# A change to a kernel

A Trainium2 kernel in raw Bass. Each change is traced through the code before it is run; then its result is given, and at the end why.

## The inputs

From the reference program:

~~~python
D_MODEL = 1024
BATCH = 1
SEQ = 512
DEPTH = 2
DEC_BATCH = 8
DEC_SEQ = 8
PAST_LEN = 2048
PAGE_SIZE = 128
N_MIXERS = 2
N_ATTN_LAYERS = (DEPTH + N_MIXERS - 1) // N_MIXERS
N_REC_LAYERS = DEPTH // N_MIXERS
N_HEADS = 16
QK_NOPE = 64
QK_ROPE = 32
V_HEAD = 64
Q_LORA = 512
KV_LORA = 256
ROPE_THETA = 10000.0
SOFTMAX_SCALE = (QK_NOPE + QK_ROPE) ** -0.5
Q_BLOCK = 128
LRU_WIDTH = D_MODEL
N_LRU_BLOCKS = 8
LRU_BLOCK = LRU_WIDTH // N_LRU_BLOCKS
LRU_C = 8.0
REC_CONV_W = 4
D_FF = 3 * D_MODEL
FFN_CONV_W = 3
EPS = 1e-6
kernel_name = "hybrid_mla_rglru_convffn_step"
~~~

The reference program's inputs, by name, type and shape:

~~~text
x_prompt: float32 [1, 512, 1024]
x_sample: float32 [8, 8, 1024]
cache_ckv: float32 [1, 160, 128, 256]
cache_krope: float32 [1, 160, 128, 32]
page_table: int32 [8, 16]
state_lru_h: float32 [1, 8, 1024]
state_lru_conv: float32 [1, 8, 3, 1024]
state_ffn_conv: float32 [2, 8, 2, 3072]
norm_mix: float32 [2, 1024]
norm_ffn: float32 [2, 1024]
attn_w_down: float32 [1, 1024, 800]
attn_g_q_lora: float32 [1, 512]
attn_w_uq: float32 [1, 512, 1536]
attn_g_kv_lora: float32 [1, 256]
attn_g_qn: float32 [1, 64]
attn_g_qr: float32 [1, 32]
attn_g_kn: float32 [1, 64]
attn_g_kr: float32 [1, 32]
attn_w_uk: float32 [1, 256, 16, 64]
attn_w_uv: float32 [1, 256, 16, 64]
attn_w_o: float32 [1, 1024, 1024]
rec_w_in: float32 [1, 1024, 2048]
rec_conv_w: float32 [1, 4, 1024]
rec_conv_b: float32 [1, 1024]
rec_w_a: float32 [1, 8, 128, 128]
rec_b_a: float32 [1, 8, 128]
rec_w_i: float32 [1, 8, 128, 128]
rec_b_i: float32 [1, 8, 128]
rec_lambda: float32 [1, 1024]
rec_w_out: float32 [1, 1024, 1024]
ffn_w_up: float32 [2, 1024, 6144]
ffn_conv_w: float32 [2, 3, 3072]
ffn_conv_b: float32 [2, 3072]
ffn_w_down: float32 [2, 3072, 1024]
~~~

## The kernel

This version passes the check below. Parts that the changes do not touch are left out, as marked.

~~~python
from contextlib import ExitStack
import concourse.bass as bass
from concourse import mybir
F32 = mybir.dt.float32
F32R = mybir.dt.float32r
I32 = mybir.dt.int32
BF16 = mybir.dt.bfloat16
ALU = mybir.AluOpType
ACT = mybir.ActivationFunctionType
AX = mybir.AxisListType
P = 128
D = 1024
DC = D // P
TP, NB, TS = 512, 8, 8
TN = NB * TS
T = TP + TN
HT = T // 2
NH, DN, DR, DV = 16, 64, 32, 64
QL, KL = 512, 256
HQ = NH * TS
PAGES, PAGE = 16, 128
SEQ_BLOCKS = PAGES + 1
FF = 3 * D
FC = FF // P
THIRDS, TF = 3, FC // 3
# ... lines 26 to 35 left out
DOWN0, UQ0, UK0, UV0, WO0 = 0, 7, 12, 15, 17
# ... lines 37 to 40 left out
AOFF = 23 - WO0
FFN0 = WO0 + 8
# ... lines 43 to 47 left out
RING, LEAD = 4, 2
R0, R1, XN, AP_ = 0, 9216, 17280, 26496
ARENA = 33920
A_UK, A_CKV, A_OT, A_V, A_QC, A_P = 0, 5120, 8576, 13184, XN, AP_
# ... lines 52 to 56 left out
def build(nc, I, O):
    with ExitStack() as ctx:
        def sb(name, shape, dt=F32):
            return ctx.enter_context(nc.sbuf_tensor(name, shape, dt))
        def sem(name):
            return ctx.enter_context(nc.semaphore(name))
        xT = sb("xT", [P, DC, T])
        raw_at = nc.sbuf_base
        raw = sb("raw", [P, RING, 1024])
        wlo = nc.alloc_sbuf_tensor_at("wlo", [P, RING, 1024], F32R, offset=raw_at)
        whi = sb("whi", [P, RING, 1024], F32R)
        cst = sb("cst", [P, C_ALL])
        arena_at = nc.sbuf_base
# ... lines 70 to 75 stand in the diff
        krw_rope = sb("krw_rope", [DR, T])
        pt = sb("pt", [1, NB * PAGES], I32)
        cols = sb("cols", [P, 32])
        mask16 = sb("mask16", [P, 2, P], BF16)
        ps = ctx.enter_context(nc.psum_tensor("ps", [P, 8, 512], F32))
        def area(off, *dims, dt=F32):
            n = 1
            for d in dims:
                n *= d
            if dt is F32:
                v = arena[:, off:off + n]
            else:
                v = nc.alloc_sbuf_tensor_at(f"split_{off}_{n}", [P, n], dt, offset=arena_at + 4 * off)[:]
            if len(dims) == 2:
                return v.rearrange("p (a b) -> p a b", a=dims[0])
            if len(dims) == 3:
                return v.rearrange("p (a b c) -> p a b c", a=dims[0], b=dims[1])
            if len(dims) == 4:
                return v.rearrange("p (a b c d) -> p a b c d", a=dims[0], b=dims[1], c=dims[2])
            return v
        def f32(v):
            return v.bitcast(F32)
# ... lines 98 to 107 left out
        nmask = cst[0:TN, C_NM:C_NM + TN]
        cosT = cst[:, C_COS:C_COS + T]
        sinT = cst[:, C_SIN:C_SIN + T]
        sq = [work[:, i * T:(i + 1) * T] for i in range(2)]
        rs = [work[:, (2 + i) * T:(3 + i) * T] for i in range(3)]
# ... lines 113 to 115 left out
        h_hi = area(R0, DC, T, dt=F32R)
        h_lo = area(R0 + DC * T, DC, T, dt=F32R)
        w_loaded = [sem(f"w_loaded{i}") for i in range(4)]
        w_hi, w_lo, w_used = sem("w_hi"), sem("w_lo"), sem("w_used")
        acc_free = [sem(f"acc_free{i}") for i in range(2)]
        block = ctx.enter_context(nc.Block())
        def load_tile(sp, t, src, it=0):
            if t >= RING:
                sp.wait_ge(w_used, t - RING + 1 + 4 * it)
            if t == UK0 + 1 + RING:
                sp.wait_ge(w_lo, UK0 + 2)
            sp.dma_start(raw[:, t % RING, :].rearrange("p (k n) -> p k n", n=P), src).then_inc(w_loaded[t % 4], 16)
        def split_hi(act, t, it=0):
            act.wait_ge(w_loaded[t % RING], loaded(t) + 16 * it)
            if t >= RING:
                act.wait_ge(w_used, t - RING + 1 + 4 * it)
            act.copy(whi[:, t % RING, :], raw[:, t % RING, :]).then_inc(w_hi, 1)
        def split_lo(pool, t, it=0):
            pool.wait_ge(w_hi, t + 1 + 4 * it)
            pool.tensor_tensor(wlo[:, t % RING, :], raw[:, t % RING, :], f32(whi[:, t % RING, :]),
                               ALU.subtract).then_inc(w_lo, 1)
        def product(pe, out, wh, wl, xh, xl, first, last):
            for o, a, b in zip(out, xh, xl):
                pe.matmul(o, wh, a, start=first, stop=False)
                pe.matmul(o, wh, b, start=False, stop=False)
            for o, a in zip(out, xh):
                mm = pe.matmul(o, wl, a, start=False, stop=last)
            return mm
# ... lines 144 to 147 left out
        def tile_product(pe, t, a, xh, xl, it=0, at=0, kn=8, ready=None, part=None):
            pe.wait_ge(w_lo, t + 1 + 4 * it)
            if a >= 2:
                pe.wait_ge(acc_free[a % 2], a // 2 + 2 * it)
            wh = whi[:, t % RING, :].rearrange("p (k n) -> p k n", n=P)
            wl = wlo[:, t % RING, :].rearrange("p (k n) -> p k n", n=P)
            for k in part or range(kn):
                if ready:
                    ready(k)
                mm = product(pe, acc(a % 2), wh[:, at + k, :], wl[:, at + k, :],
                             halves(xh[:, k, :]), halves(xl[:, k, :]), k == 0, k == kn - 1)
            return mm
        def ones_product(pe, bank, m, src, first=True, last=True, n=P):
# ... lines 161 to 180 left out
        def norm_high(act, i, c):
            act.activation(xn_hi[:, c, :], xT[:, c, :], ACT.Copy, scale=gain(i, c)).then_inc(n_hi, 1)
        def norm_chunk_act(act, i, c):
# ... lines 184 to 186 left out
            act.activation(sq[c % 2] if c else rs[1], xT[:, c, :], ACT.Square).then_inc(n_sq, 1)
        def norm_chunk_dve(dve, i, c):
            dve.wait_ge(n_hi, DC * i + c + 1)
            dve.scalar_tensor_tensor(out=xn_lo[:, c, :], in0=xT[:, c, :], scalar=gain(i, c),
                                     in1=f32(xn_hi[:, c, :]), op0=ALU.mult, op1=ALU.subtract).then_inc(n_lo, 1)
        def norm_add(pool, i, c):
            if c == 0:
                return
            pool.wait_ge(n_sq, DC * (i - 1) + c + 1)
            if c >= 2:
                pool.wait_ge(n_ac, (DC - 1) * (i - 1) + c - 1)
            pool.tensor_tensor(rs[1], rs[1], sq[c % 2], ALU.add).then_inc(n_ac, 1)
# ... lines 199 to 210 left out
        def add_x(dve, t, d, it=0):
            dve.wait_ge(w_used, t + 1 + 4 * it)
            v = xT[:, bass.ds(d, 1), :].rearrange("p a (b c) -> p (a b) c", b=2)
            dve.tensor_tensor(v, v, pair(t % 2), ALU.add).then_inc(acc_free[t % 2], 1)
        def x_added(eng, t, it=0):
            eng.wait_ge(acc_free[t % 2], (t + AOFF) // 2 + 1 + 2 * it)
        s_id, s_cst, s_nat, s_small = sem("s_id"), sem("s_cst"), sem("s_nat"), sem("s_small")
        s_x = [sem(f"s_x{i}") for i in range(5)]
# ... lines 219 to 226 left out
        def load_x(sp, i):
            if i < 4:
                sp.dma_start(xin[:, i, :], I["x_prompt"][0, i * P:(i + 1) * P, :]).then_inc(s_x[i], 16)
            else:
                sp.dma_start(xin[0:TN, 4, :], I["x_sample"].rearrange("b t d -> (b t) d")).then_inc(s_x[4], 16)
# ... lines 232 to 256 left out
        def transpose_inputs(pe):
# ... lines 258 to 263 left out
            for i in range(XTOK):
                n = P if i < 4 else TN
                pe.wait_ge(s_x[i], 16)
# ... lines 267 to 281 left out
        def input_squares(act):
            for i in range(XTOK):
                n = P if i < 4 else TN
                act.wait_ge(s_x[i], 16)
# ... lines 286 to 289 left out
        def input_root(act):
            act.wait_ge(n_ss, 1)
            act.activation(rs[0][:, 0:TP], ps[:, 6, :], ACT.Ln, bias=EPS, scale=1.0 / D)
            act.activation(rs[0][:, TP:T], ps[:, 7, 0:TN], ACT.Ln, bias=EPS, scale=1.0 / D).then_inc(n_ln, 1)
            act.wait_ge(n_ln, 1)
            act.activation(rs[0], rs[0], ACT.Exp, scale=-0.5).then_inc(n_rs, 1)
        def keep_inputs(dve):
            dve.wait_ge(rp_ps, 1)
            dve.tensor_copy(rpar[:].rearrange("p a b -> p (a b)"), ps[:, 4, 0:DC * R_ALL]).then_inc(rp_ev, 1)
            for i in range(XTOK):
# ... lines 300 to 304 left out
                dve.tensor_copy(xT[:, :, i * P:i * P + n], src).then_inc(xt_ev, 1)
# ... lines 306 to 329 left out
        d_f, d_hi, d_lo, d_ch = sem("d_f"), sem("d_hi"), sem("d_lo"), sem("d_ch")
# ... lines 331 to 345 left out
        def down_pe(pe):
            pe.wait_ge(rp_ev, 1)
            pe.wait_ge(xt_ev, XTOK)
            for t in range(7):
                tile_product(pe, t, t, xn_hi, xn_lo, ready=norm_ready(pe, 0) if t == 0 else None).then_inc(w_used, 1)
# ... lines 351 to 361 left out
        def rows_out(pe, a, blocks):
            pe.wait_ge(d_f, 6)
            pe.wait_ge(kr_ok, 1)
            pe.wait_ge(acc_free[a % 2], a // 2)
# ... lines 366 to 372 left out
        def down_high(act, c):
            act.wait_ge(d_f, c + 1)
            act.copy(cq_hi[:, c, :] if c < 4 else ckv_hi[:, c - 4, :], down_dst(c)).then_inc(d_hi, 1)
        def down_act(act):
            for t in range(7):
                split_hi(act, t + LEAD)
                act.wait_ge(acc_free[t % 2], t // 2 + 1)
# ... lines 380 to 399 left out
        def down_low(dve, c):
            dve.wait_ge(d_hi, c + 1)
            hi, lo = (cq_hi[:, c, :], cq_lo[:, c, :]) if c < 4 else (ckv_hi[:, c - 4, :], ckv_lo[:, c - 4, :])
            dve.tensor_tensor(lo, down_dst(c), f32(hi), ALU.subtract).then_inc(d_lo, 1)
        def down_evacuate(dve, t):
            dve.wait_ge(w_used, t + 1)
            if t < 6:
                dve.tensor_tensor(two(down_dst(t)), pair(t % 2), two(rs[0]), ALU.mult).then_inc(acc_free[t % 2], 1)
            else:
                dve.tensor_tensor(two(krw[0:DR, 0, :]), pair(0)[P - DR:P], two(rs[0])[P - DR:P], ALU.mult)\
                   .then_inc(acc_free[0], 1)
        def down_dve(dve):
# ... lines 412 to 417 left out
            dve.wait_ge(acc_free[0], 3)
            dve.wait_ge(acc_free[1], 2)
# ... lines 420 to 427 left out
            dve.wait_ge(acc_free[1], 3)
            dve.wait_ge(acc_free[0], 4)
# ... lines 430 to 438 left out
        def rope_key_turned(dve):
# ... lines 440 to 442 left out
            dve.tensor_tensor(krw_rope[:, :], krw[0:DR, 2, :], krw[0:DR, 3, :], ALU.add).then_inc(kr_ok, 1)
        def rows_kept(act, a, g):
            act.wait_ge(on_ps, g + 1)
            b = 2 * (a % 2)
            act.copy(onat[:, 2 * g:2 * g + 2, :], ps[:, b:b + 2, 0:KL + DR]).then_inc(acc_free[a % 2], 1)
        def down_store(sp):
            sp.wait_ge(acc_free[0], OUT_ACC[5] // 2 + 1)
            sp.dma_start(O["ckv_prompt"][0, 0].rearrange("(i p) c -> p i c", p=P), onat[:, 0:4, 0:KL]).then_inc(s_onat, 16)
# ... lines 451 to 453 left out
            sp.dma_start(O["ckv_sample"][0].rearrange("b t c -> (b t) c"), onat[0:TN, 4, 0:KL]).then_inc(s_onat, 16)
# ... lines 455 to 467 left out
        def load_uq(sp, t):
            sp.wait_ge(w_used, t - RING + 1)
            w = I["attn_w_uq"][0].rearrange("(k p) (h e) -> p k h e", p=P, e=DN + DR)
            for j in range(2):
                c = UQ_CHUNK[UQ_TILE.index(t) + j]
                for k in range(4):
                    dst = raw[:, t % 4, (4 * j + k) * P:(4 * j + k + 1) * P]
# ... lines 475 to 478 left out
                    sp.dma_start(dst.rearrange("p (h e) -> p h e", e=e), src).then_inc(w_loaded[t % 4], 16)
        def load_latent(sp, t, name, k):
            sp.wait_ge(w_used, t - RING + 1)
            if t - RING in (UK0, UK0 + 1):
                sp.wait_ge(w_lo, t - RING + 1)
            sp.dma_start(raw[:, t % RING, :], I[name][0, k * P:(k + 1) * P].rearrange("p h d -> p (h d)"))\
              .then_inc(w_loaded[t % RING], 16)
        def uk_high(act, k):
            t = UK0 + k
            act.wait_ge(w_loaded[t % RING], loaded(t))
            act.copy(uk[:, 0, k, 0:768], raw[:, t % RING, 0:768])
            act.copy(uk[:, 0, k, 896:1152], raw[:, t % RING, 768:1024]).then_inc(w_hi, 1)
        def uk_low(pool, k):
# ... lines 492 to 494 left out
            pool.tensor_tensor(uk[:, 1, k, 896:1152], raw[:, t % RING, 768:1024], f32(uk[:, 0, k, 896:1152]),
                               ALU.subtract).then_inc(w_lo, 1)
        def uk_turn(pe, k, a):
            t = UK0 + k
            pe.wait_ge(w_loaded[t % RING], loaded(t))
            pe.wait_ge(acc_free[a % 2], a // 2)
# ... lines 501 to 503 left out
            mm.then_inc(w_used, 1)
        def uk_turned(act, k, a):
            act.wait_ge(w_used, UK0 + k + 1)
# ... lines 507 to 509 left out
            act.copy(wukT[:, :, k * P:(k + 1) * P], ps[:, b:b + 2, :].rearrange("p a (j n) -> p (a j) n", n=P))\
               .then_inc(acc_free[a % 2], 1)
# ... lines 512 to 527 left out
        def uq_pe(pe):
            for p in range(12):
                mm = tile_product(pe, UQ_TILE[p], UQ_ACC[p], cq_hi, cq_lo, at=4 * (p % 2), kn=4,
                                  ready=(lambda k: pe.wait_ge(d_lo, k + 1)) if p == 0 else None)
                mm.then_inc(w_used if p % 2 else u_half, 1)
# ... lines 533 to 554 left out
        def uq_act(act):
            for p in range(12):
# ... lines 557 to 559 left out
                act.wait_ge(acc_free[a % 2], a // 2 + 1)
# ... lines 561 to 581 left out
        def uq_evacuate(dve, p):
            a = UQ_ACC[p]
            if p % 2:
                dve.wait_ge(w_used, UQ_TILE[p] + 1)
# ... lines 586 to 590 left out
            dve.tensor_copy(two(qraw[:, p % 2, :]), pair(a % 2)).then_inc(acc_free[a % 2], 1)
        def uq_finish(dve, p):
            c, a = UQ_CHUNK[p], UQ_ACC[p]
            dve.wait_ge(u_rs, p + 1)
            dve.wait_ge(acc_free[a % 2], a // 2 + 1)
# ... lines 596 to 648 left out
        def value_block(pe, i):
            if i == 0:
                pe.wait_ge(w_lo, UV0 + 2)
                pe.wait_ge(d_lo, 6)
                pe.wait_ge(acc_free[1], UK_ACC[10] // 2 + 1)
            elif i == 2:
                pe.wait_ge(acc_free[0], UQ_ACC[11] // 2 + 1)
# ... lines 656 to 682 left out
        def values_pe(pe):
# ... lines 684 to 694 left out
            pe.transpose(ps[0:n, 0, 0:P], ckv[:, 0, TP:T], ident).then_inc(w_used, 2)
            pe.transpose(ps[0:n, 0, P:2 * P], ckv[:, 1, TP:T], ident)
            pe.transpose(ps[0:n, 0, KL:KL + DR], krw_rope[:, TP:T], ident[0:DR, 0:DR]).then_inc(on_ps, 1)
            for j in range(4):
                absorbed(pe, j)
        def value_kept(eng, copy, i, s):
            eng.wait_ge(v_ps, i + 1)
            copy(vals[:, i // 2, (i % 2) * 512:(i % 2 + 1) * 512], ps[:, V_BANK[i], :]).then_inc(s, 1)
# ... lines 703 to 705 left out
        def values_dve(dve):
# ... lines 707 to 725 left out
            dve.tensor_copy(onat[0:TN, 4, :], ps[0:TN, 0, 0:KL + DR]).then_inc(on_ev, 1)
# ... lines 727 to 754 left out
        oT = area(A_OT, DC, T)
        k_mm, k_ev, k_sq, k_ss, k_ln, k_rs, k_cat, k_rope = (sem("k_mm"), sem("k_ev"), sem("k_sq"), sem("k_ss"),
                                                             sem("k_ln"), sem("k_rs"), sem("k_cat"), sem("k_rope"))
        p_s, p_max, p_exp, p_inv, p_ok, p_t, p_tev, p_o, p_oev, p_n, p_nev = (
            sem("p_s"), sem("p_max"), sem("p_exp"), sem("p_inv"), sem("p_ok"), sem("p_t"), sem("p_tev"),
            sem("p_o"), sem("p_oev"), sem("p_n"), sem("p_nev"))
        kflat = rs[2]
        UNITS = 4 * NH
        def key_pair(pe, j):
            if j >= 1:
                pe.wait_ge(k_ln, j)
            else:
                pe.wait_ge(w_lo, UK0 + 2)
# ... lines 768 to 819 left out
        def attend(pe, h):
            if h >= 2 and h % 2 == 0:
                pe.wait_ge(p_oev, h // 2)
# ... lines 823 to 850 left out
        def prompt_act(act):
            for u in range(UNITS + LAG):
# ... lines 853 to 864 left out
                if u >= LAG:
# ... lines 866 to 870 left out
                    act.copy(pT[:, h % 2, 0:qb + 1, qb * P:(qb + 1) * P],
                             ps[:, 2 + v % 2, 0:(qb + 1) * P].rearrange("p (k q) -> p k q", q=P)).then_inc(p_tev, 1)
        def prompt_dve(dve):
            for u in range(UNITS + 1):
# ... lines 875 to 890 left out
                if u < UNITS:
# ... lines 892 to 899 left out
                    if u == 32:
                        dve.memset(cpg[:, 0:PAGES, KL:KL + 1], 1.0).then_inc(s_init, 1)
            outputs(dve, 7)
        def outputs(dve, j):
# ... lines 904 to 906 left out
            dve.tensor_copy(oT[:, j, 0:TP], ps[:, 6, :]).then_inc(p_oev, 1)
        def new_block(dve, g):
            dve.wait_ge(p_n, 8 * g + 8)
            for b in range(NB):
                ins = dve.tensor_tensor(snew[0:TN, b, g * 64:(g + 1) * 64].rearrange("p (h t) -> p h t", h=8),
                                        ps[0:TN, 7, :].rearrange("p (h b t) -> p b h t", h=8, b=NB)[:, b],
                                        nmask[:, b * TS:(b + 1) * TS].unsqueeze(1).to_broadcast([TN, 8, TS]), ALU.add)
# ... lines 914 to 916 left out
        a_sb = [area(A_P + 2 * SEQ_BLOCKS * HQ + i * 512, 4, HQ) for i in range(2)]
        sqk = area(A_P + 2 * SEQ_BLOCKS * HQ + 1024, 2, 1024)
        ctxT = area(A_CKV, 2, NH, TN)
        ct_hi = area(A_CKV + 2048, 5, P, dt=F32R)
        ct_lo = area(A_CKV + 2048 + 5 * P, 5, P, dt=F32R)
        krp = sb("krp", [P, 8, DR])
# ... lines 923 to 932 stand in the diff
            return v[:, PARTS[c][0]:PARTS[c][-1] + 1, :]
        pg_in = [sem(f"pg_in{i}") for i in range(8)]
        kr_hi, kr_lo = sem("kr_hi"), sem("kr_lo")
        t_ps, t_hi, t_lo, kb_mm, kb_sq, a_ev, b_mm, sq_ok = (
            sem("t_ps"), sem("t_hi"), sem("t_lo"), sem("kb_mm"), sem("kb_sq"), sem("a_ev"), sem("b_mm"),
            sem("sq_ok"))
        g_ln, g_rs, g_s1, g_s = sem("g_ln"), sem("g_rs"), sem("g_s1"), sem("g_s")
        q_hi, q_lo = sem("q_hi"), sem("q_lo")
        x_max, x_mt, x_m, x_dg, x_mb, x_sub, x_exp, x_ctx, x_inv, x_cx, x_ct, x_cev = (
            sem("x_max"), sem("x_mt"), sem("x_m"), sem("x_dg"), sem("x_mb"), sem("x_sub"), sem("x_exp"),
            sem("x_ctx"), sem("x_inv"), sem("x_cx"), sem("x_ct"), sem("x_cev"))
# ... lines 944 to 946 left out
        def page_load(sp, b, par, i, free):
# ... lines 948 to 953 left out
            sp.dma_start(cpg[:, par * PAGES + i, 0:KL], src).then_inc(pg_in[i % 8], 16)
# ... lines 955 to 975 left out
        def page_products(pe, b, par, i):
            pe.wait_ge(t_lo, b * PAGES + i + 1)
            later = i >= 1 or not first(b)
            if i == 0:
                pe.wait_ge(q_hi, b + 1)
                pe.wait_ge(q_lo, b + 1)
            c0 = [0, 384, 768 if par else 896]
            for j in range(3):
                if later:
                    pe.wait_ge(kb_sq, 3 * (b * PAGES + i) - 2 + j)
                    if j == 2:
                        pe.wait_ge(a_ev, b * PAGES + i)
# ... lines 988 to 1001 left out
        def tail_pe(pe, b, par, i):
            if i == 3:
                pe.wait_ge(x_max, b + 1)
                pe.wait_ge(x_cev, b + 1)
                pe.transpose(ps[:, 7, 0:P], mx, ident).then_inc(x_mt, 1)
            if i == 5:
                pe.wait_ge(x_dg, b + 1)
                pe.matmul(ps[:, 7, P:2 * P], ones, dg, start=True, stop=True).then_inc(x_mb, 1)
            if 10 <= i <= 13:
                if i == 10:
                    pe.wait_ge(x_sub, 4 * b + 4)
                pe.wait_ge(x_exp, 4 * b + i - 9)
                for k in PARTS[i - 10]:
                    n = P if k < PAGES else TN
                    rhs = cpg[:, par * PAGES + k, 0:KL + 1] if k < PAGES else cnat[:, :]
                    mm = pe.matmul(ps[:, 7, 0:KL + 1], s_all[par][0:n, k, :], rhs, start=(k == 0),
                                   stop=(k == SEQ_BLOCKS - 1))
                if i == 13:
                    mm.then_inc(x_ctx, 1)
            if i == 15:
                pe.wait_ge(x_cx, b + 1)
                for k in range(2):
                    mm = pe.transpose(ps[:, 7, k * P:(k + 1) * P], cx[:, k * P:(k + 1) * P], ident)
                mm.then_inc(x_ct, 1)
        def seq_pe(pe, b, par, tail, last):
            for i in range(PAGES):
                if i < PAGES - 1:
                    turn(pe, b, par, i + 1)
                elif not last:
                    turn(pe, b + 1, 1 - par, 0)
                page_products(pe, b, par, i)
                if tail:
                    tail_pe(pe, b - 1, 1 - par, i)
        def hi_act(act, b, par, i):
# ... lines 1036 to 1038 left out
            n = 3 * P if i % 4 == 0 else KL
            if i % 4 == 0 and (i or not first(b)):
                act.wait_ge(kr_hi, b * PAGES + i)
            act.copy(ct_all(ct_hi, i), ps[:, 3 + i % 2, 0:n]).then_inc(t_hi, 1)
# ... lines 1043 to 1046 left out
            act.copy(krT[0:DR, i % 2, :], rope_rows(ct_hi, i))
            act.copy(krT[DR:2 * DR, i % 2, :], rope_rows(ct_hi, i)).then_inc(kr_hi, 1)
# ... lines 1049 to 1054 left out
        def query_act(act, b, par, first):
# ... lines 1056 to 1058 left out
            act.copy(qr_s[0:DR, par, :], rope)
            act.copy(qr_s[2 * DR:3 * DR, par, :], rope)
            c0 = 768 if par else 1152
            act.copy(uk[:, 0, :, c0:c0 + P], f32(qabs[0][:, :, bass.ds(b, 1), :]).rearrange("p k a q -> p k (a q)"))\
               .then_inc(q_hi, 1)
        def query_dve(dve, b, par, first):
# ... lines 1065 to 1068 left out
            c0 = 768 if par else 1152
            dve.tensor_copy(uk[:, 1, :, c0:c0 + P], f32(qabs[1][:, :, bass.ds(b, 1), :]).rearrange("p k a q -> p k (a q)"))
            dve.wait_ge(q_hi, b + 1)
            dve.tensor_tensor(qr_s[DR:2 * DR, par, :], snew[DN:DN + DR, bass.ds(b, 1), :].rearrange("p a q -> p (a q)"),
                              f32(qr_s[2 * DR:3 * DR, par, :]), ALU.subtract)
            dve.tensor_copy(s_all[par][0:TN, PAGES, :], snew[0:TN, bass.ds(b, 1), :].rearrange("p a q -> p (a q)"))\
# ... lines 1075 to 1080 stand in the diff
                    hi_act(act, b, par, i + 1)
                elif not last:
                    hi_act(act, b + 1, 1 - par, 0)
                for j in range(3):
                    act.wait_ge(kb_mm, 3 * (b * PAGES + i) + j + 1)
                    if j == 0 and (i >= 2 or not first(b)):
                        act.wait_ge(sq_ok, b * PAGES + i - 1)
                    if j < 2:
                        dst, src = sqk[:, i % 2, j * 384:(j + 1) * 384], ps[:, j, 0:384]
                    else:
                        dst, src = sqk[:, i % 2, 768:1024], ps[:, 2, P * par:P * par + 256]
                    act.activation(dst, src, ACT.Square).then_inc(kb_sq, 1)
# ... lines 1093 to 1100 left out
        def lo_dve(dve, b, par, i):
# ... lines 1102 to 1104 left out
            n = 3 * P if i % 4 == 0 else KL
            if i % 4 == 0 and (i or not first(b)):
                dve.wait_ge(kr_lo, b * PAGES + i)
            dve.tensor_tensor(ct_all(ct_lo, i), ps[:, 3 + i % 2, 0:n], f32(ct_all(ct_hi, i)), ALU.subtract).then_inc(t_lo, 1)
# ... lines 1109 to 1111 left out
        def group_dve(dve, b, par, g):
            n = b * 4 + g
            dve.wait_ge(g_rs, n + 1)
            dve.wait_ge(a_ev, b * PAGES + 4 * g + 4)
            dst = s_all[par][:, 4 * g:4 * g + 4, :].rearrange("p a (h t) -> p (a h) t", t=TS)
            dve.tensor_tensor(dst, a_sb[g % 2].rearrange("p a (h t) -> p (a h) t", t=TS),
# ... lines 1118 to 1121 left out
            dve.tensor_tensor(flat, flat, ps[:, 5 + g % 2, :], ALU.add).then_inc(g_s, 1)
            dve.wait_ge(g_s, n + 1)
            if g == 0:
                if not (isinstance(b, int) and b == 0):
                    dve.wait_ge(x_max, b)
                dve.tensor_tensor(run, flat[:, 0:2 * P], flat[:, 2 * P:4 * P], ALU.max).then_inc(x_run, 1)
            else:
                for k in range(2):
                    dve.wait_ge(x_run, b * 8 + 2 * g - 1 + k)
                    dve.tensor_tensor(run, run, flat[:, 2 * k * P:2 * (k + 1) * P], ALU.max).then_inc(x_run, 1)
        def tail_dve(dve, b, par, i):
            if i == 2:
                dve.wait_ge(x_run, 8 * b + 7)
                dve.tensor_tensor(mx, run[:, 0:P], run[:, P:2 * P], ALU.max).then_inc(x_run, 1)
                dve.wait_ge(x_run, 8 * b + 8)
                dve.wait_ge(q_lo, b + 1)
                dve.tensor_tensor(mx, mx, s_all[par][:, PAGES, :], ALU.max).then_inc(x_max, 1)
            if i == 4:
# ... lines 1140 to 1142 left out
                dve.tensor_scalar(dg, ident, cols[:, 12:13], None, ALU.mult).then_inc(x_dg, 1)
            if 6 <= i <= 9:
# ... lines 1145 to 1147 left out
                dve.tensor_tensor(v, v, ps[:, 7, P:2 * P].unsqueeze(1).to_broadcast([P, len(PARTS[i - 6]), HQ]),
                                  ALU.subtract).then_inc(x_sub, 1)
            if i == 14:
                dve.wait_ge(x_ctx, b + 1)
                dve.reciprocal(cols[:, 13:14], ps[:, 7, KL:KL + 1]).then_inc(x_inv, 1)
                dve.wait_ge(x_inv, b + 1)
                dve.tensor_scalar(cx, ps[:, 7, 0:KL], cols[:, 13:14], None, ALU.mult).then_inc(x_cx, 1)
            if i == 15:
# ... lines 1156 to 1159 left out
                ins.then_inc(x_cev, 1)
        def seq_dve(dve, b, par, tail, last):
            for i in range(PAGES):
                if i < PAGES - 1:
                    lo_dve(dve, b, par, i + 1)
                elif not last:
# ... lines 1166 to 1168 left out
                dve.wait_ge(kb_sq, 3 * n + 3)
                dve.tensor_copy(a_sb[(i // 4) % 2][:, i % 4, :], ps[:, 2, q0:q0 + HQ]).then_inc(a_ev, 1)
                dve.tensor_reduce(ssq[:, (i // 4) % 2, (i % 4) * NH:(i % 4 + 1) * NH],
                                  sqk[:, i % 2, :].rearrange("p (h e) -> p h e", e=DN), AX.X, ALU.add)\
# ... lines 1173 to 1180 left out
                if i == 14 and not last:
                    query_dve(dve, b + 1, 1 - par, isinstance(b, int) and b == 0)
        LAST = NB - 1
        def sample_pe(pe):
            turn(pe, 0, 0, 0)
            pe.wait_ge(p_oev, 8)
            pe.wait_ge(p_nev, 2)
            pe.wait_ge(s_init, 2)
            seq_pe(pe, 0, 0, False, False)
            for r in range(3):
# ... lines 1191 to 1208 stand in the diff
            act.wait_ge(qa_lo, 4)
            query_act(act, 0, 0, True)
            seq_act(act, 0, 0, False, False)
            with act.Fori(0, 3) as r:
                seq_act(act, r * 2 + 1, 1, True, False)
                seq_act(act, r * 2 + 2, 0, True, False)
            seq_act(act, LAST, 1, True, True)
# ... lines 1216 to 1228 stand in the diff
            lo_dve(dve, 0, 0, 0)
            dve.memset(s_all[0][TN:P, PAGES, :], NEG).then_inc(x_cev, 1)
            dve.memset(s_all[1][TN:P, PAGES, :], NEG)
            dve.memset(cpg[:, PAGES:2 * PAGES, KL:KL + 1], 1.0).then_inc(s_init, 1)
            query_dve(dve, 0, 0, True)
            seq_dve(dve, 0, 0, False, False)
            with dve.Fori(0, 3) as r:
                seq_dve(dve, r * 2 + 1, 1, True, False)
                seq_dve(dve, r * 2 + 2, 0, True, False)
            seq_dve(dve, LAST, 1, True, True)
            group_dve(dve, LAST, 1, 3)
# ... lines 1240 to 1251 stand in the diff
            for b in range(2):
                if b:
                    sp.wait_ge(s_init, 2)
                for i in range(PAGES):
                    page_load(sp, b, b % 2, i, False)
# ... lines 1257 to 1261 left out
            sp.dma_start(uv2, I["attn_w_uv"][0].rearrange("(k p) h d -> p k (h d)", p=P)).then_inc(s_uv, 16)
# ... lines 1263 to 1265 left out
        def proj_act(act, t0, i, split):
            for d in range(DC):
                if t0 + d + LEAD > split:
                    split_hi(act, t0 + d + LEAD)
                x_added(act, t0 + d)
                norm_chunk_act(act, i, d)
        def proj_dve(dve, t0, i):
            for d in range(DC):
                add_x(dve, t0 + d, d)
                x_added(dve, t0 + d)
                norm_chunk_dve(dve, i, d)
        def proj_pool(pool, t0, i):
            for d in range(DC):
# ... lines 1279 to 1287 stand in the diff
                    mm = tile_product(pe, OUT0 + d, OUT0 + d + AOFF, h_hi, h_lo, part=part,
                                      ready=(lambda k: pe.wait_ge(r_yl, k + 1)) if d == 0 else None)
                    if part[0]:
                        mm.then_inc(w_used, 1)
            states_pe(pe)
            for d in range(2, DC):
                tile_product(pe, OUT0 + d, OUT0 + d + AOFF, h_hi, h_lo).then_inc(w_used, 1)
        fnat = area(AP_, FF)
        frow = area(AP_, FF)
        FT = (FW - 1) * (1 + NB)
        ftail = snew[:].rearrange("p a b -> p (a b)")[:, 0:2 * FC * FT].rearrange("p (f t) -> p f t", f=FC)
        GB = TP + FW - 1
# ... lines 1300 to 1305 left out
        S = {k: sem(f"f_{k}") for k in ("nat", "par", "parev", "conv", "silu", "h", "ch", "tail", "tailev", "store")}
        def gate_out(dve, pr_, buf, pad, w):
            dve.tensor_tensor(buf[:, pad:pad + HT], ps[:, 2 * pr_, 0:HT], rs[0][:, 0:HT], ALU.mult)
            dve.tensor_tensor(buf[:, pad + HT:pad + TP], ps[:, 2 * pr_ + 1, 0:TP - HT], rs[0][:, HT:TP], ALU.mult)
            dst = buf[:, TP + pad:TP + pad + NB * w].rearrange("p (b t) -> p b t", t=w)[:, :, pad:pad + TS]
            return dve.tensor_tensor(dst, ps[:, 2 * pr_ + 1, TP - HT:HT].rearrange("p (b t) -> p b t", t=TS),
                                     rs[0][:, TP:T].rearrange("p (b t) -> p b t", t=TS), ALU.mult)
# ... lines 1313 to 1327 left out
        def ffn_pe(pe, l, t0, i):
            def up(s, r, first):
                for j in range(2):
                    t = t0 + 2 * j
                    it = s * 6 + r
                    tile_product(pe, t, t + AOFF, xn_hi, xn_lo, it,
                                 ready=norm_ready(pe, i) if first and j == 0 else None).then_inc(w_used, 1)
# ... lines 1335 to 1341 left out
                    tile_product(pe, t + 1, t + AOFF + 1, xn_hi, xn_lo, it).then_inc(w_used, 1)
            def down(s, r, j):
                t = t0 + 16 + j
                tile_product(pe, t, t + AOFF, h_hi, h_lo, s * 6 + r,
                             ready=(lambda k: pe.wait_ge(S["h"], l * FC + s * TF + k + 1)) if j == 0 else None)\
                    .then_inc(w_used, 1)
# ... lines 1348 to 1408 left out
        def ffn_dve(dve, l, t0, nxt):
# ... lines 1410 to 1415 left out
            def up(s, r):
                for j in range(2):
# ... lines 1418 to 1424 left out
                    dve.wait_ge(w_used, t + 1 + 4 * it)
                    gate_out(dve, t % 2, gb[:, j, :], FW - 1, SG).then_inc(acc_free[t % 2], 1)
                    dve.wait_ge(acc_free[t % 2], (t + AOFF) // 2 + 1 + 2 * it)
                    last = ftail[:, bass.ds(f, 1), l * FT:(l + 1) * FT].rearrange("p a b -> p (a b)")
# ... lines 1429 to 1436 left out
                    dve.scalar_tensor_tensor(out=cb[:, j, 0:CBN], in0=gb[:, j, 2:2 + CBN],
                                             scalar=par[:, F_CW + 2:F_CW + 3], in1=cb[:, j, 0:CBN],
                                             op0=ALU.mult, op1=ALU.add).then_inc(S["conv"], 1)
                    dve.wait_ge(S["silu"], F + 1)
                    dve.wait_ge(w_used, t + 2 + 4 * it)
# ... lines 1442 to 1444 left out
                    dve.tensor_tensor(hf[:, j, TP:T].rearrange("p (b t) -> p b t", t=TS),
                                      cb_new(j), ps[:, 2 * q + 1, TP - HT:HT].rearrange("p (b t) -> p b t", t=TS),
                                      ALU.mult).then_inc(acc_free[q], 1)
                    dve.wait_ge(acc_free[q], (t + 7) // 2 + 1 + 2 * it)
# ... lines 1449 to 1452 left out
                    dve.tensor_tensor(hl, hf[:, j, :], f32(hh), ALU.subtract).then_inc(S["h"], 1)
# ... lines 1454 to 1481 left out
        def tails_act(act, second):
            for c in range(4, FC // 4) if second else range(4):
                act.wait_ge(S["tail"], c + 1)
                act.copy(frow[0:2 * FT, c * 512:(c + 1) * 512], ps[0:2 * FT, 4 + c % 4, :]).then_inc(S["tailev"], 1)
# ... lines 1486 to 1570 left out
        def rec_pe(pe):
            for n in range(DC + 1):
                if n < DC:
                    t = xr_t(n)
                    tile_product(pe, t, t + AOFF, xn_hi, xn_lo, ready=norm_ready(pe, 2) if n == 0 else None)\
                        .then_inc(w_used, 1)
# ... lines 1577 to 1583 left out
                tile_product(pe, t, t + AOFF, xn_hi, xn_lo).then_inc(w_used, 1)
# ... lines 1585 to 1601 left out
        def rec_high(act, n):
            act.wait_ge(r_y, n + 1)
            act.copy(h_hi[:, n, :], yh).then_inc(r_yh, 1)
        def rec_low(dve, n):
            dve.wait_ge(r_yh, n + 1)
            dve.tensor_tensor(h_lo[:, n, :], yh, f32(h_hi[:, n, :]), ALU.subtract).then_inc(r_yl, 1)
        def rec_act(act):
            act.wait_ge(s_gw, 32)
            for g in range(2):
                act.copy(gw[:, g, 0, :, :].rearrange("p a b -> p (a b)"), gw_raw[:, g, :]).then_inc(res_h, 1)
            for n in range(DC + 1):
                if n < 2:
                    split_hi(act, xr_t(n) + LEAD)
                if n < DC:
# ... lines 1616 to 1618 left out
                    src, dst = prompt_new(xcv[:, n % 2, :], 0), xch[:, n % 2, :]
                    act.copy(dst[:, 0:TP], src[0])
                    act.copy(dst[:, TP:T].rearrange("p (b t) -> p b t", t=TS), src[1]).then_inc(r_hi, 1)
                if n >= 2:
                    rec_high(act, n - 2)
                if n:
                    rec_finish_act(act, n - 1)
                    t = gb_t(n - 1)
                    act.wait_ge(acc_free[t % 2], (t + AOFF) // 2 + 1)
# ... lines 1628 to 1630 left out
        def rec_finish_dve(dve, n, ch):
            dve.wait_ge(r_ti, n + 1)
            xp_, xs_ = prompt_new(xcv[:, n % 2, :], 0)
            new = lambda v: v[:, TP:T].rearrange("p (b t) -> p b t", t=TS)
# ... lines 1635 to 1637 left out
            dve.scalar_tensor_tensor(out=mm_, in0=mm_, scalar=1.0, in1=th, op0=ALU.add, op1=ALU.mult).then_inc(r_m, 1)
            t = gb_t(n)
            dve.wait_ge(w_used, t + 1)
            dve.tensor_tensor(two(gl[:, n % 2, :]), pair(t % 2), two(rs[0]), ALU.mult).then_inc(acc_free[t % 2], 1)
# ... lines 1642 to 1648 left out
            ch(dve.tensor_tensor_scan(mm_, aa, ri, 0.0, ALU.mult, ALU.add))
            dve.tensor_copy(hl[:, n, 0:1], mm_[:, TP - 1:TP])
            dve.tensor_copy(hl[:, n, 1:1 + NB].unsqueeze(2), new(mm_)[:, :, TS - 1:TS])
            dve.wait_ge(r_ge, n + 1)
            dve.tensor_tensor(yh, mm_, gl[:, n % 2, :], ALU.mult).then_inc(r_y, 1)
        def rec_dve(dve, ch):
            dve.memset(xrb[:, :, 0:XP], 0.0)
            for n in range(DC):
# ... lines 1657 to 1662 left out
                dve.wait_ge(w_used, t + 1)
                gate_out(dve, t % 2, buf, XP, XS).then_inc(acc_free[t % 2], 1)
                dve.wait_ge(acc_free[t % 2], (t + AOFF) // 2 + 1)
                dve.tensor_copy(hl[:, n, 1 + NB:1 + NB + XP], buf[:, TP:XW])
                dve.tensor_copy(hl[:, n, 1 + NB + XP:HL].rearrange("p (w b) -> p b w", b=NB),
                                buf[:, XW:XB].rearrange("p (b t) -> p b t", t=XS)[:, :, TS:XS])
                ch(dve.tensor_scalar(out, buf[:, 0:XC], rpar[:, n, R_CW:R_CW + 1], rpar[:, n, R_CB:R_CB + 1],
                                     ALU.mult, ALU.add))
                for k in range(1, RW):
                    ins = dve.scalar_tensor_tensor(out=out, in0=buf[:, k:k + XC],
                                                   scalar=rpar[:, n, R_CW + k:R_CW + k + 1], in1=out,
                                                   op0=ALU.mult, op1=ALU.add)
# ... lines 1675 to 1679 left out
                dve.tensor_tensor(lo[:, 0:TP], src[0], hi[:, 0:TP], ALU.subtract)
                new = lambda v: v[:, TP:T].rearrange("p (b t) -> p b t", t=TS)
                dve.tensor_tensor(new(lo), src[1], new(hi), ALU.subtract).then_inc(r_lo, 1)
# ... lines 1683 to 1689 left out
        def gw_pool(pool):
            for g in range(2):
                pool.wait_ge(res_h, g + 1)
                pool.tensor_tensor(gw[:, g, 1, :, :].rearrange("p a b -> p (a b)"), gw_raw[:, g, :],
                                   f32(gw[:, g, 0, :, :]).rearrange("p a b -> p (a b)"), ALU.subtract)\
# ... lines 1695 to 1702 left out
        def rec_store(sp):
            sp.wait_ge(rp_ev, 2)
            sp.dma_start(O["lru_h_prompt"][0], hn[0:1, :]).then_inc(s_onat, 16)
            sp.dma_start(O["lru_h_sample"][0], hn[1:1 + NB, :]).then_inc(s_onat, 16)
            sp.dma_start(O["lru_conv_prompt"][0, 0], hn[1 + NB:1 + NB + XP, :]).then_inc(s_onat, 16)
            for w in range(XP):
# ... lines 1709 to 1715 stand in the diff
            pe.wait_ge(acc_free[1 - last % 2], (last - 1) // 2 + 1)
            for i in range(5):
                n = P if i < 4 else TN
                b = 2 * (i % 2)
                if i >= 2:
                    pe.wait_ge(xt_ev, XTOK + i - 1)
                for c in range(DC):
                    mm = pe.transpose(ps[0:n, b + c // 4, (c % 4) * P:(c % 4 + 1) * P], xT[:, c, i * P:i * P + n], ident)
                mm.then_inc(xt_ps, 1)
        def out_dve(dve):
            for i in range(5):
                n = P if i < 4 else TN
# ... lines 1728 to 1734 stand in the diff
            for i in range(5):
# ... lines 1736 to 1742 stand in the diff
            load_x(sp, 0)
            load_x(sp, 1)
            load_tile(sp, 0, down_src(0))
            for i in range(2, XTOK):
                load_x(sp, i)
# ... lines 1748 to 1762 left out
            for d in range(4):
                load_tile(sp, WO0 + d, wo(d))
            down_store(sp)
            sample_sp(sp)
            for d in range(4, DC):
                load_tile(sp, WO0 + d, wo(d))
# ... lines 1769 to 1773 left out
                load_tile(sp, OUT0 + d, out(d))
                if d == 3:
                    rec_store(sp)
            sp.wait_ge(s_onat, 160)
            ffn_load(sp, 1, FFN1)
# ... lines 1779 to 1786 stand in the diff
                split_lo(pool, t)
            for k in range(2):
# ... lines 1789 to 1797 stand in the diff
                split_lo(pool, t)
            proj_pool(pool, OUT0, 3)
            ffn_pool(pool, FFN1, None)
        @block.scalar
        def _(act):
            act.preload_act_table_set("natural_log_exp_and_others")
            load_rows(act)
            input_squares(act)
            split_hi(act, 0)
            act.wait_ge(rp_ev, 1)
            act.wait_ge(xt_ev, XTOK)
            for c in range(DC):
                norm_high(act, 0, c)
                if c == 4:
                    split_hi(act, 1)
            input_root(act)
            down_act(act)
            decay_act(act)
            uq_act(act)
# ... lines 1817 to 1823 stand in the diff
            ffn_act(act, 1, FFN1, 3, None)
        @block.vector
        def _(dve):
            ch = Chain(dve, d_ch)
            keep_inputs(dve)
            down_dve(dve)
            uq_dve(dve)
# ... lines 1831 to 1837 stand in the diff
            states_dve(dve)
            proj_dve(dve, OUT0, 3)
            ffn_dve(dve, 1, FFN1, None)
            out_dve(dve)
        @block.tensor
        def _(pe):
# ... lines 1844 to 1860 left out
_OUTS = [("y_prompt", (1, TP, D)), ("y_sample", (NB, TS, D)), ("ckv_prompt", (1, 1, TP, KL)),
         ("krope_prompt", (1, 1, TP, DR)), ("ckv_sample", (1, NB, TS, KL)), ("krope_sample", (1, NB, TS, DR)),
# ... lines 1863 to 1865 left out
def constants():
# ... lines 1867 to 1878 left out
    j = np.arange(TN)
    ok = (j[:, None] // TS == j[None, :] // TS) & (j[:, None] <= j[None, :])
    c[:TN, C_NM:C_NM + TN] = np.where(ok, 0.0, NEG)
    pos = np.concatenate([np.arange(TP), PAGES * PAGE + np.arange(TN) % TS]).astype(np.float32)
# ... lines 1883 to 1893 left out
    arrays, I, O = {}, {}, {}
# ... lines 1895 to 1897 left out
        I[name] = nc.dram_tensor(f"in_{name}", a.shape, _mybir.dt.from_np(a.dtype), kind="ExternalInput").ap()
# ... lines 1899 to 1903 left out
~~~

## The check

Each version is built for the chip and then run in the instruction-level simulator with its race detector on. The run must end, and the outputs must be finite and agree with the reference within bounds. A version can fail by a data race, a semaphore race, a deadlock, NaN or inf, wrong values, a read of memory that it has not written, or a refusal by the build. The simulator fills memory that was never written with NaN and refuses most reads of bytes that still belong to an earlier tile.

## Change 1, to the kernel above

~~~diff
--- before.py
+++ after.py
@@ -70,6 +70,7 @@
         arena = sb("arena", [P, ARENA])
         rpar = sb("rpar", [P, DC, R_ALL])
         smallg = sb("smallg", [P, 12])
+        work_at = (nc.sbuf_base + 31) // 32 * 32
         work = sb("work", [P, 5 * T])
         snew = sb("snew", [P, NB, HQ])
         cnat = sb("cnat", [TN, KL + 1])
@@ -923,10 +924,10 @@
         krT = sb("krT", [3 * DR, 2, P], F32R)
         qr_s = sb("qr_s", [3 * DR, 2, HQ], F32R)
         ssq = sb("ssq", [P, 2, 4 * NH])
-        cx = area(A_V, KL)
-        mx = area(A_V + 256, P)
-        dg = area(A_V + 384, P)
-        run = area(A_V + 512, 2 * P)
+        cx = work[:, 0:KL]
+        mx = work[:, 256:256 + P]
+        dg = work[:, 384:384 + P]
+        run = work[:, 512:512 + 2 * P]
         x_run = sem("x_run")
         PARTS = [range(0, 5), range(5, 9), range(9, 13), range(13, SEQ_BLOCKS)]
         def part(v, c):
@@ -1075,6 +1076,11 @@
                .then_inc(q_lo, 1)
         def seq_act(act, b, par, tail, last):
             for i in range(PAGES):
+                if last and i % 2 and i < 8:
+                    if i == 1:
+                        act.wait_ge(q_hi, NB)
+                        act.wait_ge(q_lo, NB)
+                    split_hi(act, WO0 + i // 2)
                 if i == 8 and not last:
                     query_act(act, b + 1, 1 - par, isinstance(b, int) and b == 0)
                 if i < PAGES - 1:
@@ -1191,18 +1197,68 @@
                 seq_pe(pe, r * 2 + 1, 1, True, False)
                 seq_pe(pe, r * 2 + 2, 0, True, False)
             seq_pe(pe, LAST, 1, True, True)
-            for i in range(PAGES):
+            wo_prompt(pe, 0, range(DC))
+            tail_pe(pe, LAST, 1, 3)
+            wo_prompt(pe, 1, range(4))
+            tail_pe(pe, LAST, 1, 5)
+            wo_prompt(pe, 1, range(4, DC))
+            for i in range(9, 14):
                 tail_pe(pe, LAST, 1, i)
+            wo_prompt(pe, 2, range(4))
+            tail_pe(pe, LAST, 1, 15)
+            wo_prompt(pe, 2, range(4, 6))
             pe.wait_ge(s_uv, 16)
             pe.wait_ge(x_cev, NB + 1)
             for h in range(NH):
                 r = slice(DV * (h % 2), DV * (h % 2) + DV)
                 for k in range(2):
-                    mm = pe.matmul(ps[r, 0, (h // 2) * TN:(h // 2 + 1) * TN], uv2[:, k, h * DV:(h + 1) * DV],
+                    mm = pe.matmul(ps[r, 6, (h // 2) * TN:(h // 2 + 1) * TN], uv2[:, k, h * DV:(h + 1) * DV],
                                    ctxT[:, k, h, :], start=(k == 0), stop=(k == 1))
             mm.then_inc(o_mm, 1)
+            wo_prompt(pe, 2, range(6, DC))
+        WO_EARLY = 3
+        op_hi = area(A_V, DC, TP, dt=F32R)
+        op_lo = area(A_OT, DC, T, dt=F32R)
+        os_hi = nc.alloc_sbuf_tensor_at("os_hi", [P, DC, TN], F32R, offset=work_at + 4 * 4 * T)
+        os_lo = nc.alloc_sbuf_tensor_at("os_lo", [P, DC, TN], F32R, offset=work_at + 4 * 2 * T)
+        o_pl = sem("o_pl")
+        def wo_tile(t):
+            return (whi[:, t % RING, :].rearrange("p (k n) -> p k n", n=P),
+                    wlo[:, t % RING, :].rearrange("p (k n) -> p k n", n=P))
+        def wo_bank(d):
+            return (2, 0, 3, 1)[d % 4]
+        def wo_out(d):
+            return ps[:, wo_bank(d), :], ps[:, 4 + d % 4, 0:TN]
+        def wo_prompt(pe, d, ks):
+            if ks[0] == 0:
+                pe.wait_ge(w_lo, WO0 + d + 1)
+                if d == 0:
+                    pe.wait_ge(o_pl, 2 * DC)
+                    pe.wait_ge(kb_sq, 3 * PAGES * NB)
+                    pe.wait_ge(a_ev, PAGES * NB)
+            wh, wl = wo_tile(WO0 + d)
+            for k in ks:
+                product(pe, [wo_out(d)[0]], wh[:, k, :], wl[:, k, :], [op_hi[:, k, :]], [op_lo[:, k, 0:TP]],
+                        k == 0, k == DC - 1)
+        def wo_sample(pe, d):
+            wh, wl = wo_tile(WO0 + d)
+            for k in range(DC):
+                mm = product(pe, [wo_out(d)[1]], wh[:, k, :], wl[:, k, :], [os_hi[:, k, :]], [os_lo[:, k, :]],
+                             k == 0, k == DC - 1)
+            return mm
+        def wo_prompt_pool(pool):
+            pool.wait_ge(p_oev, DC)
+            for c in range(DC):
+                pool.tensor_copy(op_hi[:, c, :], oT[:, c, 0:TP]).then_inc(o_pl, 1)
+                pool.wait_ge(o_pl, 2 * c + 1)
+                pool.tensor_tensor(op_lo[:, c, 0:TP], oT[:, c, 0:TP], f32(op_hi[:, c, :]), ALU.subtract).then_inc(o_pl, 1)
+        def wo_add(dve, d):
+            t = WO0 + d
+            dve.wait_ge(w_used, t + 1)
+            main, new = wo_out(d)
+            dve.tensor_tensor(xT[:, d, 0:TP], xT[:, d, 0:TP], main, ALU.add)
+            dve.tensor_tensor(xT[:, d, TP:T], xT[:, d, TP:T], new, ALU.add).then_inc(acc_free[t % 2], 1)
         uv2 = area(A_UK, 2, D)
-        o_hi, o_lo = h_hi, h_lo
         o_mm, o_ev = sem("o_mm"), sem("o_ev")
         def sample_act(act):
             hi_act(act, 0, 0, 0)
@@ -1216,13 +1272,8 @@
             group_act(act, LAST, 3)
             for c in range(4):
                 part_exp(act, LAST, 1, c)
-            for d in range(LEAD):
-                split_hi(act, WO0 + d)
-            act.wait_ge(x_cev, NB + 1)
-            for c in range(DC):
-                if c == 0:
-                    act.wait_ge(o_ev, 1)
-                act.copy(o_hi[:, c, :], oT[:, c, :]).then_inc(d_hi, 1)
+            act.wait_ge(o_ev, 1)
+            act.copy(os_hi[:], oT[:, :, TP:T]).then_inc(d_hi, 1)
         def sample_dve(dve):
             dve.wait_ge(p_tev, UNITS)
             dve.wait_ge(p_o, NH)
@@ -1240,12 +1291,9 @@
             for i in range(PAGES):
                 tail_dve(dve, LAST, 1, i)
             dve.wait_ge(o_mm, 1)
-            dve.tensor_copy(oT[:, :, TP:T], ps[:, 0, :].rearrange("p (c t) -> p c t", c=DC)).then_inc(o_ev, 1)
-            for c in range(DC):
-                dve.wait_ge(d_hi, c + 7)
-                if c >= DC - 2:
-                    dve.wait_ge(d_lo, c + 1)
-                dve.tensor_tensor(o_lo[:, c, :], oT[:, c, :], f32(o_hi[:, c, :]), ALU.subtract).then_inc(d_lo, 1)
+            dve.tensor_copy(oT[:, :, TP:T], ps[:, 6, :].rearrange("p (c t) -> p c t", c=DC)).then_inc(o_ev, 1)
+            dve.wait_ge(d_hi, 7)
+            dve.tensor_tensor(os_lo[:], oT[:, :, TP:T], f32(os_hi[:]), ALU.subtract).then_inc(d_lo, 1)
         def sample_sp(sp):
             sp.wait_ge(s_small, 16 * SMALL_DMAS)
             sp.wait_ge(p_n, 8)
@@ -1279,9 +1327,14 @@
                 split_lo(pool, t0 + d + LEAD)
                 norm_add(pool, i, d)
         def attention_out_pe(pe):
+            pe.wait_ge(d_lo, 7)
             for d in range(DC):
-                tile_product(pe, WO0 + d, WO0 + d + AOFF, o_hi, o_lo,
-                             ready=(lambda k: pe.wait_ge(d_lo, k + 7)) if d == 0 else None).then_inc(w_used, 1)
+                if d >= WO_EARLY:
+                    t = WO0 + d
+                    if d >= 4:
+                        pe.wait_ge(acc_free[t % 2], (t + AOFF) // 2 - 1)
+                    wo_prompt(pe, d, range(DC))
+                wo_sample(pe, d).then_inc(w_used, 1)
         def rec_out_pe(pe):
             for part in (range(DC - 1), range(DC - 1, DC)):
                 for d in range(2):
@@ -1709,7 +1762,6 @@
                 row = 1 + NB + XP + w * NB
                 sp.dma_start(O["lru_conv_sample"][0, :, w, :], hn[row:row + NB, :]).then_inc(s_onat, 16)
         yn = area(R1, 2, D)
-        s_y = [sem("s_y0"), sem("s_y1")]
         def out_pe(pe):
             last = TILES - 1 + AOFF
             pe.wait_ge(acc_free[last % 2], last // 2 + 1)
@@ -1728,7 +1780,7 @@
                 b = 2 * (i % 2)
                 dve.wait_ge(xt_ps, XTOK + i + 1)
                 if i >= 2:
-                    dve.wait_ge(s_y[i % 2], 16 * (i // 2))
+                    dve.wait_ge(s_x[i % 2], 16 + 16 * (i // 2))
                 dve.tensor_copy(yn[0:n, i % 2, :].rearrange("p (a b) -> p a b", a=2), ps[0:n, b:b + 2, :])\
                    .then_inc(xt_ev, 1)
         def out_store(sp):
@@ -1736,7 +1788,7 @@
                 n = P if i < 4 else TN
                 sp.wait_ge(xt_ev, XTOK + i + 1)
                 dst = O["y_prompt"][0, i * P:(i + 1) * P, :] if i < 4 else O["y_sample"].rearrange("b t d -> (b t) d")
-                sp.dma_start(dst, yn[0:n, i % 2, :]).then_inc(s_y[i % 2], 16)
+                sp.dma_start(dst, yn[0:n, i % 2, :]).then_inc(s_x[i % 2], 16)
         @block.sync
         def _(sp):
             sp.dma_start(cst[:, 0:2 * P], I["consts"][:, 0:2 * P]).then_inc(s_id, 16)
@@ -1779,8 +1831,8 @@
             ffn_store(sp)
             out_store(sp)
             sp.wait_ge(S["store"], 96)
-            sp.wait_ge(s_y[0], 48)
-            sp.wait_ge(s_y[1], 32)
+            sp.wait_ge(s_x[0], 64)
+            sp.wait_ge(s_x[1], 48)
         @block.gpsimd
         def _(pool):
             for t in range(UK0):
@@ -1789,9 +1841,13 @@
                 uk_low(pool, k)
             for t in range(UQ_TILE[11], WO0):
                 split_lo(pool, t)
-            for d in range(LEAD):
+            wo_prompt_pool(pool)
+            for d in range(4):
                 split_lo(pool, WO0 + d)
-            proj_pool(pool, WO0, 1)
+            for d in range(DC):
+                if d >= 4 - LEAD:
+                    split_lo(pool, WO0 + d + LEAD)
+                norm_add(pool, 1, d)
             ffn_pool(pool, FFN0, 2)
             gw_pool(pool)
             for t in range(REC0 + LEAD, OUT0 + LEAD):
@@ -1817,7 +1873,7 @@
             values_act(act)
             prompt_act(act)
             sample_act(act)
-            proj_act(act, WO0, 1, WO0 + LEAD - 1)
+            proj_act(act, WO0, 1, WO0 + 3)
             ffn_act(act, 0, FFN0, 1, 2)
             rec_act(act)
             proj_act(act, OUT0, 3, OUT0 + LEAD)
@@ -1831,7 +1887,10 @@
             values_dve(dve)
             prompt_dve(dve)
             sample_dve(dve)
-            proj_dve(dve, WO0, 1)
+            for d in range(DC):
+                wo_add(dve, d)
+                x_added(dve, WO0 + d)
+                norm_chunk_dve(dve, 1, d)
             decay_dve(dve, ch)
             ffn_dve(dve, 0, FFN0, 2)
             rec_dve(dve, ch)
~~~

### Trace

1. Hunks in order.
 - `work_at` records the address of `work`.
 - `cx`, `mx`, `dg`, `run` move from A_V to `work[:, 0:768]`.
 - `seq_act` gains `split_hi(WO0..WO0+3)` at i = 1, 3, 5, 7 of the last sequence.
 - `sample_pe` interleaves `wo_prompt` with the last tail, and the value product moves from bank 0 to bank 6.
 - New views: `op_hi`, `op_lo` (arena), `os_hi`, `os_lo` (in `work`). New semaphore `o_pl`, new helpers.
 - `sample_act` and `sample_dve` split only the 64 sample columns, so `d_hi` and `d_lo` each reach 7.
 - `attention_out_pe` finishes d = 3..7 and does the sample part.
 - `s_y` becomes `s_x[0..1]`.
 - Pool gets `wo_prompt_pool` and four early `split_lo`; `proj_act` split bound becomes WO0+3; DVE uses `wo_add`.

2. Arena bytes. T = 576.
 - `op_hi` covers 13184 + 8·512 = 17280, which is exactly XN. `op_lo` covers 8576..13184, the same floats as `oT`.
 - Does anything live in A_V during the sample phase? `vals` did, and the four small buffers have left. Pool starts with `pool.wait_ge(p_oev, DC)`. The eighth `p_oev` comes from `outputs(dve, 7)`, which evacuates the last head pair, so the reads of `vals` are over.
 - The declaration of `vals` is left out, so whether a generated view name repeats cannot be read.

3. In-place low half. `op_lo[:, c, 0:TP] = oT - op_hi` writes over its own input element for element; `pool.wait_ge(o_pl, 2 * c + 1)` orders the copy first. DVE later writes only `oT[:, :, TP:T]`, disjoint bytes. `o_pl` ends at 16, and PE waits `2 * DC` = 16. The outputs are F32R in SBUF, legal for Pool.

4. `work` layout.
 - sq[0] is 0..576, sq[1] to 1152, rs[0] to 1728, rs[1] to 2304, rs[2] to 2880.
 - The small buffers sit in sq[0] and sq[1]. `os_lo` takes 512 floats from 1152 (rs[0]); `os_hi` takes 512 from 2304 (rs[2]), inside 2880.
 - `smallg` is 48 bytes, which explains the rounding to 32. Without padding, a shift of up to 28 bytes would still fit in the 64 spare floats.
 - Who used sq before `run` is written? `sample_dve` opens with waits for `p_tev` UNITS and `p_o` NH, after the prompt's ACT and PE work.
 - Who writes sq next? `norm_chunk_act` writes after `x_added`, hence after `w_used`, which follows the last tail on PE. rs[1] is disjoint from `os_lo` and `os_hi`; rs[0] is the norm result, formed only after all eight chunks.

5. Early splits.
 - t = 17..20 use slots 1, 2, 3, 0 and wait for `w_used` 14..17; the value tiles raise it to 17 with `then_inc(w_used, 2)`.
 - Could whi hold something still read? The new wait names `q_hi` and `q_lo` at NB, protecting the readers of `qabs`. `query_act` for b = 7 is issued at i = 8 of b = 6 and `query_dve` at i = 14, so both counts reach 8 without needing sequence 7's ACT work. No cycle arises.
 - The placement of `qabs` is left out. The loads of WO0..WO0+3 were already issued before `sample_sp`.

6. PE wait chain for `wo_prompt(0)`.
 - It needs `w_lo` 18, `o_pl` 16, `kb_sq` 384, `a_ev` 128.
 - ACT makes 3·16·8 = 384 squares and DVE 128 copies, neither waiting on the output projection. Pool's `split_lo(17)` needs `w_hi` 18, from i = 1 of the last sequence. It proceeds.
 - Tail indices: 3, 5, 9..13 and 15 are called; 0, 1, 2, 4, 6, 7, 8, 14 have no code in `tail_pe`. Nothing is lost.

7. PSUM banks.
 - Prompt outputs d = 0, 1, 2, 3 use banks 2, 0, 3, 1. Banks 0..2 held page products, closed by `kb_sq` and `a_ev`. Bank 3 held turned pages, closed by `t_lo` 128 in the last `page_products`.
 - The tail uses bank 7 and the value product bank 6, so the paused groups of d = 1 and d = 2 in banks 0 and 3 are not cleared. The PSUM page of the Trainium skill says a first matmul clears its whole bank on the quadrants it writes; separate banks keep the paused sums.
 - Bank 6 was read by `group_dve(LAST, 1, 3)`. PE waits `x_cev` NB+1 = 9: one from the memset and eight tails. The ninth is behind that group on DVE's queue.
 - Sample outputs use banks 4..7 after `d_lo` 7. That follows `o_ev`, so bank 6 has been copied out and bank 7's tail is complete.

8. Reuse with numbers.
 - AOFF = 6. Before WO0, accumulators 0..22 give `acc_free[0]` = 12 and `acc_free[1]` = 11. `wo_add(0)` raises [1] to 12, and `x_added(17)` asks 23//2+1 = 12.
 - d = 4, t = 21 asks 27//2-1 = 12 on [1]: d = 0 read. d = 5 asks 13 on [0]: d = 1 read. d = 7, t = 24 asks 14 on [0]: d = 3 read.
 - The next accumulator is 31, in banks 2 and 3, asking 15 on [1]: the even d, exactly the users of banks 2 and 3. Accumulator 32 asks 16 on [0]: the odd d, banks 0 and 1. The permutation fits.

9. Pipeline d = 3..7.
 - PE d = 4 needs `w_lo` 22. Pool issues `split_lo(21)` at d = 2, after `norm_add(1)`, which needs `n_sq` 2. That needs `wo_add(1)`, whose `w_used` 19 comes before PE's d = 3.
 - ACT at d = 2 splits 21, whose load needs `w_used` 18. At d = 7 it splits 26, needing 23, from `wo_sample(5)`. No circular wait.
 - Slots 17..19 stay live until `wo_sample` raises `w_used`; reloads wait for that.

10. DVE and ACT sample split. Bank 6 to `oT` tail, `o_ev` 1, `os_hi`, `d_hi` 6+1 = 7, `os_lo`, `d_lo` 7. PE waits 7. The counts agree. `wo_add` puts its increment on the second add; the first is earlier in the same FIFO engine, and the two write disjoint columns.

11. Output stores. `s_x[0]` and `s_x[1]` already hold 16. For i = 2 the wait is 32, for i = 4 it is 48; finals are 64 (three stores) and 48 (two). Store i+2 is issued only after store i was waited for by DVE, so increments on one semaphore do not mix.

12. Later writers of 8576..17280. `op_hi` and `op_lo` are read until d = 7. DVE's next work, `decay_dve` and `ffn_dve`, follows `wo_add(7)`; ACT's follows `x_added` of d = 7. A DMA into that range in left-out lines cannot be excluded, but the printed `fnat` lies at AP_, beyond it.

13. Weighing. No printed line gives a fault. The riskiest new access is the early overwrite of whi while queries may still be read; the waits for `q_hi` and `q_lo` at NB close it. Remaining risk lies in unseen lines: view names and other residents of whi or the arena. The forecast is that the version passes.

Verdict before the run: it passes the check (chance of passing: 77 in 100).

### Result

The version passed the check. It also gave the right result on a Trainium2 chip.

## Why change 1 passed

A near version failed with a data race:

~~~text
PsumBankConflict: PSUM bank conflict (core 0): DVE READ(ps) and the earlier PE WRITE(ps) both use PSUM bank 4, partitions 0-31, and nothing orders them: the earlier instruction is PE instruction #4351 and engine DVE is only synchronized with PE instructions through #4332.
Prior Instruction I-14800 :  PE Matmult out=[dt.float32@ps_set+2112:[[4096, 128], [1, 64]]] in=[dt.float32r@os_hi_64_set+384:[[512, 128], [1, 64]], dt.float32r@whi_set+2816:[[4096, 128], [1, 128]]] start_tensor_calc=False stop_tensor_calc=False tile_size=(128, 128) tile_position=(0, 0) 
[cut]
~~~

From that version to this one:

~~~diff
--- before.py
+++ after.py
@@ -1229,5 +1229,5 @@
             return (2, 0, 3, 1)[d % 4]
         def wo_out(d):
-            return ps[:, wo_bank(d), :], ps[:, 4 + d // 4, (d % 4) * TN:(d % 4 + 1) * TN]
+            return ps[:, wo_bank(d), :], ps[:, 4 + d % 4, 0:TN]
         def wo_prompt(pe, d, ks):
             if ks[0] == 0:
~~~

The place that could most easily break is PSUM sharing between PE and DVE. PE issues `wo_sample` for d = 0, 1, 2 with no wait on DVE between them, while `wo_add(dve, d)` starts as soon as `dve.wait_ge(w_used, t + 1)` holds.

The line that keeps it right is `return ps[:, wo_bank(d), :], ps[:, 4 + d % 4, 0:TN]`. Samples 0..3 get banks 4, 5, 6, 7. Reuse begins at d = 4, where `pe.wait_ge(acc_free[t % 2], (t + AOFF) // 2 - 1)` asks 12 on `acc_free[1]`; only `wo_add(0)` raises it from 11, after its last read.

The near version's `4 + d // 4` put d = 0..3 in bank 4. Its message shows the PE write at `ps_set+2112` = 4·512 + 64: bank 4, the columns of d = 1. `whi_set+2816` is slot 2, k = 6, so t = 18. That is the 19th matmul of `wo_sample(1)`, and 4351 − 19 = 4332, likely the matmul of d = 0 that carries `w_used`. The DVE read is likely `wo_add(0)`.

The message and the PSUM page agree on the rule: two engines must not use one bank and quadrant at once, even at disjoint columns. The near version on a chip: not run.

The trace in hindsight. Step 7 decided it, with banks 4..7 for the sample outputs; steps 8 and 10 cover their reuse: `acc_free` at 12 before d = 4, 13 before d = 5 and 14 before d = 7, each posted by the second add of `wo_add`.

The account is incomplete: it says sample outputs "use banks 4..7" but does not ask why d = 1 may be written while DVE reads d = 0, and step 13 ranks `whi` as the riskiest access instead.

Steps 2, 5 and 12 left open repeated view names, the placement of `qabs` and an unseen DMA into the arena. The build and the clean simulator run settle these for this version; the correct chip result agrees.

To carry over. When several small matmul outputs are packed into PSUM and drained one by one by another engine while PE writes the next ones with no wait between them, check that each undrained output has its own bank within its partitions, and that a wait on the drain precedes each bank's reuse; disjoint columns do not suffice.
